# A change to a kernel

A Trainium2 kernel in Tile. Each change is traced through the code before it is run; then its result is given, and at the end why.

## The inputs

From the reference program:

~~~python
D_MODEL = 1024
BATCH = 1
SEQ = 512
DEPTH = 2
GRID_W = 64
CTX_LEN = 256
N_EVEN = (DEPTH + 1) // 2
N_ODD = DEPTH // 2
S5_WIDTH = D_MODEL // 2
S5_GROUP = 16
S5_GROUPS = S5_WIDTH // S5_GROUP
S5_STATE = 64
NA_WIDTH = D_MODEL - S5_WIDTH
NA_HEAD_DIM = 64
NA_HEADS = NA_WIDTH // NA_HEAD_DIM
NA_WIN_R = 8
NA_WIN_C = 16
IN_WIDTH = S5_WIDTH + 3 * NA_WIDTH
MIX_WIDTH = S5_WIDTH + NA_WIDTH
D_FF = 4 * D_MODEL
N_MOD = 6
EPS = 1e-6
NEG_INF = -1e30
kernel_name = 'hybrid_s5_natten_fnet_dit_trunk'
_drawn_inputs = setup_inputs
def setup_inputs(seed: int = 0) -> dict:
    key = jax.random.key(seed)
    ks = jax.random.split(key, 24)
    f32 = jnp.float32
    def nrm(k, shape, std):
        return jax.random.normal(k, shape, f32) * std
    G, P, H = S5_GROUPS, S5_STATE, S5_GROUP
    x = nrm(ks[0], (BATCH, SEQ, D_MODEL), 1.0)
    c = nrm(ks[1], (BATCH, D_MODEL), 1.0)
    ctx = nrm(ks[2], (BATCH, CTX_LEN, D_MODEL), 1.0)
    c_ctx = nrm(ks[3], (D_MODEL,), 1.0)
    w_mod = nrm(ks[4], (DEPTH, D_MODEL, N_MOD * D_MODEL), 0.5 * D_MODEL ** -0.5)
    b_mod = nrm(ks[5], (DEPTH, N_MOD * D_MODEL), 0.02)
    norm_g = 1.0 + nrm(ks[6], (DEPTH, 4, D_MODEL), 0.05)
    w_in = nrm(ks[7], (N_EVEN, D_MODEL, IN_WIDTH), D_MODEL ** -0.5)
    w_out_even = nrm(ks[8], (N_EVEN, MIX_WIDTH, D_MODEL), MIX_WIDTH ** -0.5)
    s5_lam_re = -0.5 + nrm(ks[9], (N_EVEN, 2, G, P), 0.01)
    s5_lam_im = math.pi * jnp.arange(P, dtype=f32) + nrm(ks[10], (N_EVEN, 2, G, P), 0.01)
    s5_log_dt = jax.random.uniform(ks[11], (N_EVEN, 2, G), f32, minval=math.log(1e-3), maxval=math.log(1e-1))
    s5_b_re = nrm(ks[12], (N_EVEN, 2, G, P, H), (2.0 * H) ** -0.5)
    s5_b_im = nrm(ks[13], (N_EVEN, 2, G, P, H), (2.0 * H) ** -0.5)
    s5_c_re = nrm(ks[14], (N_EVEN, 2, G, H, P), (2.0 * P) ** -0.5)
    s5_c_im = nrm(ks[15], (N_EVEN, 2, G, H, P), (2.0 * P) ** -0.5)
    s5_d = nrm(ks[16], (N_EVEN, S5_WIDTH), 1.0)
    s5_w_glu = nrm(ks[17], (N_EVEN, S5_WIDTH, S5_WIDTH), S5_WIDTH ** -0.5)
    na_rpb = nrm(ks[18], (N_EVEN, NA_HEADS, 2 * NA_WIN_R - 1, 2 * NA_WIN_C - 1), 0.1)
    w_fourier = nrm(ks[19], (N_ODD, D_MODEL, D_MODEL), D_MODEL ** -0.5)
    w_ff1 = nrm(ks[20], (DEPTH, D_MODEL, D_FF), D_MODEL ** -0.5)
    w_ff2 = nrm(ks[21], (DEPTH, D_FF, D_MODEL), D_FF ** -0.5)
    return {'x': x, 'c': c, 'ctx': ctx, 'c_ctx': c_ctx, 'w_mod': w_mod, 'b_mod': b_mod, 'norm_g': norm_g,
            'w_in': w_in, 'w_out_even': w_out_even, 's5_lam_re': s5_lam_re, 's5_lam_im': s5_lam_im,
            's5_log_dt': s5_log_dt, 's5_b_re': s5_b_re, 's5_b_im': s5_b_im, 's5_c_re': s5_c_re,
            's5_c_im': s5_c_im, 's5_d': s5_d, 's5_w_glu': s5_w_glu, 'na_rpb': na_rpb,
            'w_fourier': w_fourier, 'w_ff1': w_ff1, 'w_ff2': w_ff2}
def setup_inputs(seed=0):
    import zlib
    import numpy as np
    out = dict(_drawn_inputs(seed))
    spreads = {}
    factors = {'s5_lam_re': 8.0,
     's5_b_re': 3.148,
     's5_b_im': 3.249,
     's5_c_re': 3.163,
     's5_c_im': 3.212,
     'na_rpb': 8.0}
    for name, (base, spread) in spreads.items():
        noise = np.random.default_rng([zlib.crc32(name.encode()), seed]).standard_normal(out[name].shape)
        drawn = base * np.exp(spread * noise) if base else spread * noise
        out[name] = __import__('jax').numpy.asarray(drawn.astype(out[name].dtype))
    for name, factor in factors.items():
        out[name] = (out[name] * factor).astype(out[name].dtype)
    return out
~~~

## The kernel

This version passes the check below. Parts that the changes do not touch are left out, as marked.

~~~python
import math
from contextlib import ExitStack
import concourse.bass as bass
import concourse.tile as tile
from concourse import mybir
F32 = mybir.dt.float32
F32R = mybir.dt.float32r
U32 = mybir.dt.uint32
I32 = mybir.dt.int32
AF = mybir.ActivationFunctionType
ALU = mybir.AluOpType
AX = mybir.AxisListType
PSUM = bass.MemoryType.PSUM
DRAM = bass.MemoryType.DRAM
D = 1024
S = 512
# ... lines 17 to 19 left out
MULT, ADD, SUB, MAX, MIN = ALU.mult, ALU.add, ALU.subtract, ALU.max, ALU.min
# ... lines 21 to 24 left out
LN2B = math.log(2.0) - LN2A
TP1 = 6.28125
TP2 = 0.0019350051879882812
TP3 = 2.0 * math.pi - TP1 - TP2
class Weights:
# ... lines 30 to 33 left out
    def _tile(self, dt, tag, n0, n1):
        n = self.n[tag]
        self.n[tag] += 1
        pool = self.pools[tag][n % len(self.pools[tag])]
        t = pool.tile([128, self.SIZE], dt, tag=tag, name=f"{tag}{n}", bufs=self.pools[tag].count(pool))
        return t[:, 0:n0 * n1].rearrange("p (a b) -> p a b", a=n0)
    def raw(self, src, n0, n1):
        t = self._tile(F32, "wraw", n0, n1)
        if src is not None:
            self.nc.sync.dma_start(t, src)
# ... lines 44 to 56 stand in the diff
            self.nc.gpsimd.dma_start(t, src)
        return parts
def interleave(*gens):
    live = list(gens)
    while live:
        for g in list(live):
            for _ in range(g[1]):
# ... lines 64 to 68 left out
def chain(*gens):
    for g in gens:
        yield from g
def trunk(tc, I, out, dump=None):
    nc = tc.nc
    V, A, P, T, SY = nc.vector, nc.scalar, nc.gpsimd, nc.tensor, nc.sync
    es = ExitStack()
    def pool(name, bufs=1, side=None, space=None):
        if space is DRAM:
            return tc.tile_pool(name=name, bufs=bufs, space=space)
        kw = {} if space is None else {"space": space}
        return tc.tile_pool(name=name, bufs=bufs, side=side, reuse_waits="tile", **kw)
    def mm3(ps, lh, ll, rh, rl, start, stop):
        T.matmul(ps, lh, rh, start=start, stop=False)
        T.matmul(ps, lh, rl, start=False, stop=False)
        T.matmul(ps, ll, rh, start=False, stop=stop)
    with es:
        cst = es.enter_context(pool("cst"))
        sml = es.enter_context(pool("sml", bufs=4))
        drp = es.enter_context(pool("drp", space=DRAM))
        wp = es.enter_context(pool("wp", side="right"))
        bigp = es.enter_context(pool("bigp", side="right"))
        ps = es.enter_context(pool("ps", space=PSUM))
        W = Weights(nc, [wp, wp], [wp, wp])
        def ps_mm(nm="mm"):
# ... lines 94 to 101 stand in the diff
        SY.dma_start(K0, I["cst"])
        cT = K0[:, 0:16].rearrange("p (k c) -> p k c", c=2)
        bm1, bm0, ng = K0[:, 16:24], K0[:, 24:32], K0[:, 32:40]
        lam, ldt, sel = K0[:, 40:168].rearrange("p (c n) -> p c n", c=2), K0[:, 168:232], K0[0:4, 232:234]
        ident = cst.tile([128, 128], F32, name="ident")
# ... lines 107 to 112 stand in the diff
        P.memset(quart, 1 << 30)
        nidx = s5.tile([128, 98], I32, name="nidx")
        cs = cst.tile([128, 8, 2], F32, name="cs")
        csr = s5.tile([128, 8, 4], F32R, name="csr")
        A.activation(cs, cT, AF.Tanh, scale=0.5)
        V.tensor_scalar(cs, cs, 0.5, 0.5, MULT, ADD)
        V.tensor_tensor(cs, cs, cT, MULT)
        A.copy(csr[:, :, 0:2], cs)
        V.tensor_tensor(csr[:, :, 2:4], cs, csr[:, :, 0:2].bitcast(F32), SUB)
        def rstd(src, junk):
            ss = sml.tile([128, 1], F32, tag="ss", name="ss")
            A.activation(junk, src, AF.Square, accum_out=ss)
            ms = sml.tile([128, 1], F32, tag="ms", name="ms")
            P.tensor_scalar(ms, ss, 1.0 / D, EPS, MULT, ADD)
            r = sml.tile([128, 1], F32, tag="rstd", name="rstd")
            P.tensor_tensor(r, ms, mhalf, ALU.pow)
            return r
# ... lines 130 to 157 stand in the diff
        ch, cl = cc[:, 0], cc[:, 1]
        XY = s5.tile([128, 2, 64, 9], F32, name="XY")
        FK = s5.tile([128, 2, 64, 8], F32, name="FK")
        Fi = s5.tile([128, 32], I32, name="Fi")
        lam8 = s5.tile([128, 32], F32, name="lam8")
        dT = s5.tile([16, 32], F32, name="dT")
        def win(i):
            return W.pair(I["w_in"][0, :, i * 256:(i + 1) * 256].rearrange("(k p) n -> p k n", p=128), 8, 256)
        def proj(dst, wh, wl, xh, xl):
            for k in range(8):
                mm3(dst, wh[:, k], wl[:, k], xh[:, k], xl[:, k], k == 0, k == 7)
        stx = ExitStack()
        st1 = stx.enter_context(pool("st1"))
        wmp = stx.enter_context(pool("wmp", bufs=2))
        zp = stx.enter_context(pool("zp", bufs=2))
        def load_mod(k):
            wm = wmp.tile([128, 8, 2, 128], F32, tag="wm", name="wm")
            for s_, slot in enumerate((1, 0)):
                SY.dma_start(wm[:, :, s_], I["w_mod"][0, :, slot * D + k * 128: slot * D + (k + 1) * 128]
# ... lines 177 to 180 left out
        for t in range(6):
            src = I["xP"][t * 128:(t + 1) * 128] if t < 4 else I["ctx"][(t - 4) * 128:(t - 3) * 128]
            x_ = st1.tile([128, D], F32, name=f"xt{t}")
            (A if t % 2 else SY).dma_start(x_, src)
            xt.append(x_)
        wms[1] = load_mod(1)
        def cmul(dre, dim_, src, bre, bim, t1, t2):
            V.tensor_tensor(t1, src, bre, MULT)
            V.tensor_tensor(t2, src, bim, MULT)
            V.tensor_tensor(dre, t1[:, 0], t2[:, 1], SUB)
            V.tensor_tensor(dim_, t1[:, 1], t2[:, 0], ADD)
        with pool("s5t", side="right") as st:
# ... lines 193 to 219 left out
            nn, r, ab, sn, co = (small(n) for n in ("nn", "r", "ab", "sn", "co"))
# ... lines 221 to 277 left out
        Ac = s5.tile([128, 8, 2], F32, name="Ac")
        Bc = s5.tile([128, 8, 2], F32, name="Bc")
# ... lines 280 to 285 left out
        def mod_cols(k):
# ... lines 287 to 294 left out
            pg = ps_mm("gp")
# ... lines 296 to 313 left out
        for s_ in range(10):
# ... lines 315 to 318 left out
            if s_ >= 2:
                k = s_ - 2
                for mt in range(4):
                    wh, wl = wu[mt // 2]
                    cw = slice((mt % 2) * 128, (mt % 2) * 128 + 128)
# ... lines 324 to 334 left out
        for mt in range(4):
# ... lines 336 to 340 left out
            cw = slice((mt % 2) * 128, (mt % 2) * 128 + 128)
# ... lines 342 to 344 left out
        def qkv_gen():
            for grp in (4, 5, 6, 7, 2, 3):
                wh, wl = win(grp)
                kind = ("q", "k", "v")[grp // 2 - 1]
                half = grp % 2
                if kind in "qk":
                    for m in range(2):
                        mt = half * 2 + m
                        cw = slice(m * 128, m * 128 + 128)
# ... lines 354 to 365 left out
                else:
                    co = slice(half * 256, half * 256 + 256)
                    for t in range(4):
                        tk = slice(t * 128, (t + 1) * 128)
# ... lines 370 to 374 left out
                    for t in range(2):
                        tk = slice(t * 128, (t + 1) * 128)
# ... lines 377 to 443 left out
        def s5_scan(b):
# ... lines 445 to 472 left out
            def scan(z, dec):
                zf, df = z.rearrange("p c g n -> p c (g n)"), dec.rearrange("p g n -> p (g n)")
# ... lines 475 to 488 left out
            for d in range(2):
                rows = slice(d * 64, d * 64 + 64)
                cw = slice(2 * d, 2 * d + 64)
# ... lines 492 to 501 left out
            c0 = (b % 2) * 64
            A.copy(y8[:, :, c0:c0 + 64].rearrange("p t (g h) -> p t g h", g=4), py.rearrange("p g t h -> p t g h"))
            yield
            if b % 2:
                yt = ps_mm("yt").rearrange("p (t n) -> p t n", t=8)
                for t in range(8):
                    T.transpose(yt[:, t], y8[:, t], ident[0:64, 0:64])
                A.copy(gh[:, b // 2].rearrange("p (c r t) -> p t r c", c=8, r=8),
                       yt.rearrange("p t (r c) -> p t r c", r=8))
                yield
        def s5_gen():
            for b in range(8):
                yield from s5_scan(b)
                if b + 2 < 8:
                    yield from s5_params(b + 2)
        for b in range(2):
            for _ in s5_params(b):
                pass
        wd = drp.tile([8, 5, 8, 15, 8], F32, name="wd")
        for i in range(8):
            SY.dma_start(wd[i].rearrange("a h r c -> a (h r) c"),
                         bass.AP(I["rpb"].tensor, 7 - i, [[8, 5], [47, 120], [1, 8]]))
        interleave((s5_gen(), 1), (qkv_gen(), 1))
        sx.close()
        if dump:
            dump("y", gh)
            dump("qT", qT)
            dump("kT", kT)
        wp2 = es.enter_context(pool("wp2", side="right"))
        W.pools["whi"] = W.pools["wlo"] = [wp, wp, wp2]
# ... lines 532 to 538 stand in the diff
        ml = mixp.tile([128, 8, S], F32R, name="ml")
        nab = mx.enter_context(pool("nab"))
        RM = big("acc", F32, "RM")
        Rb = RM[:, 0:2048].rearrange("p (a h f) -> p a h f", a=4, h=8)
        for b in range(2):
            for r in range(8):
                p0 = b * 64 + r * 8
                SY.dma_start(Rb[p0:p0 + 8].rearrange("p a h f -> p (a h) f"),
                             wd[:, 1 - b:5 - b, :, 7 - r:15 - r].rearrange("i a h r c -> i (a h) (r c)"))
        msk = RM[:, 2048:2816].rearrange("p (v a f) -> p v a f", v=3, a=4)
        SY.dma_start(msk, I["mask"])
        Rv = Rb.rearrange("p a h f -> p h a f")
        N0, N1 = big("fh", F32, "N0"), big("fl", F32, "N1")
        bias = []
        for v, a0, na, bt in ((0, 1, 3, N0[:, 2048:3584]), (1, 0, 4, N0[:, 0:2048]), (2, 0, 3, N1[:, 0:1536])):
            bt = bt.rearrange("p (h n) -> p h n", h=8)
            P.tensor_tensor(bt.rearrange("p h (a f) -> p h a f", a=na), Rv[:, :, a0:a0 + na],
                            msk[:, v, None, a0:a0 + na].to_broadcast([128, 8, na, 64]), ADD)
            bias.append(bt)
# ... lines 558 to 560 left out
        def na_gen():
            cts = []
            for ct in range(4):
                if ct == 0:
                    slabs = [(0, 64, vl[0:64, 0]), (64, 128, vl[:, 1])]
                elif ct == 3:
# ... lines 567 to 569 left out
                bt = bias[0 if ct == 0 else 2 if ct == 3 else 1]
# ... lines 571 to 573 left out
            def scores(i):
                ct, h = divmod(i, 8)
                bt, nl, k0, _ = cts[ct]
# ... lines 577 to 585 left out
                nm = sml.tile([128, 1], F32, tag="nm", name="nm")
# ... lines 587 to 609 left out
            for i in range(38):
# ... lines 611 to 618 left out
                yield
        def glu_gen():
            gHL = big("acc", F32R, "gHL").rearrange("p (c k n) -> p c k n", c=2, k=4)
            gH, gL = gHL[:, 0], gHL[:, 1]
            for k in range(4):
                e1 = nab.tile([128, 512], F32, tag="e1", name="e1")
                e2 = ps_mm("e2")
# ... lines 626 to 629 left out
                A.activation(e2, e1, AF.Tanh, scale=math.sqrt(2.0 / math.pi))
                V.scalar_tensor_tensor(y, e2, 1.0, y, ADD, MULT)
                A.activation(y, y, AF.Copy, scale=0.25)
                split_to(gH[:, k], gL[:, k], y)
                yield
            wh, wl = W.pair(I["w_glu"].rearrange("(k p) n -> p k n", p=128), 4, 512)
            yield
            for m in range(4):
                pz = ps_mm("pz")
                for k in range(4):
                    mm3(pz, wh[:, k, m * 128:m * 128 + 128], wl[:, k, m * 128:m * 128 + 128], gH[:, k], gL[:, k],
                        k == 0, k == 3)
                tz = nab.tile([128, 512], F32, tag="e1", name="tz")
                A.activation(tz, pz, AF.Tanh)
# ... lines 644 to 659 stand in the diff
        mx.close()
        if dump:
            dump("mh", mh)
            dump("ml", ml)
        hp = es.enter_context(pool("hp"))
# ... lines 665 to 691 stand in the diff
        def act_tile(nm):
            return acts.tile([128, 514], F32R, tag="ah", name=nm + "h", bufs=6), \
                acts.tile([128, 514], F32R, tag="al", name=nm + "l", bufs=6)
        def small_tile(dt, nm):
            return acts.tile([128, 512], dt, tag="rl", name=nm, bufs=2)
        def load1(layer, c):
            return W.pair(I["w_ff1"][layer, :, c * 256:(c + 1) * 256].rearrange("(k p) n -> p k n", p=128), 8, 256)
        def load2(layer, p_, hf):
# ... lines 700 to 706 stand in the diff
                wh, wl = wo[2 * hf + k // 4]
# ... lines 708 to 736 stand in the diff
            acc = acc_tile("facc")
            act = {}
            def ff1(f, half=None):
                c = f // 2
                if c not in w1:
                    w1[c] = load1(layer, c)
# ... lines 743 to 751 stand in the diff
                rl = small_tile(F32, "rl")[:, 0:n1 - n0]
                A.activation(rl, pf, AF.Relu)
                A.activation(ah[:, n0:n1], rl, AF.Square)
                V.tensor_tensor(rl, rl, rl, MULT)
                V.tensor_tensor(al[:, n0:n1], rl, ah[:, n0:n1].bitcast(F32), SUB)
            def ff2(p_):
                ws = [load2(layer, p_, hf) for hf in range(2)]
                order = [(hf, t) for hf in range(2) for t in range(4)]
                if p_ == 7:
# ... lines 761 to 767 stand in the diff
                        mm3(pt, ah[:, tk], al[:, tk], ws[hf][0][:, j], ws[hf][1][:, j], j == 0, j == 3)
                    dst = acc[:, t, hf * 512:hf * 512 + 512]
                    if p_ == 0:
                        A.copy(dst, pt)
                    else:
                        V.tensor_tensor(dst, dst, pt, ADD)
                    if p_ == 7 and hf == 1:
                        residual(t, acc[:, t], G)
# ... lines 776 to 782 left out
            for p_ in range(8):
                if p_ < 7:
                    ff1(4 * p_ + 4)
                ff2(p_)
                for _ in range(5):
                    next(extra, None)
                if p_ < 7:
                    for f in range(3):
                        ff1(4 * p_ + 5 + f)
            for _ in extra:
                pass
# ... lines 794 to 859 stand in the diff
        SY.dma_start(hr.rearrange("t (o d) -> o t d", o=2), hd[257:512].rearrange("t (o d) -> o t d", o=2)[:, ::-1])
        stage1(3)
        WF = I["w_fourier"]
        wq = {}
        def stack3(src, o, hs, ls):
            n = src.shape[1]
            f = wkp.tile([128, 512], F32, tag="z", name="s3", bufs=2)
            P.memset(f[0:65], 0.0)
            rh = small_tile(F32R, "rh")[0:1, 0:n]
            A.copy(rh, src)
            for r in hs:
                A.copy(f[r:r + 1, 0:n], rh.bitcast(F32))
# ... lines 872 to 878 stand in the diff
            for o in range(2):
                SY.dma_start(wr[:, 2 * o:2 * o + 2], WF[o:512:2, cols].rearrange("(k p) n -> p k n", p=128))
            SY.dma_start(wv[1:128, 0], I["wfr"][1:255:2, cols])
# ... lines 882 to 888 stand in the diff
            V.tensor_tensor(wr, wr, wv, SUB)
            P.memset(wr[0:1, 0], 0.0)
# ... lines 891 to 918 stand in the diff
        SY.dma_start(h[:, 2], hd[128:256])
        SY.dma_start(h[:, 3], hr[127:255])
        oa = acc_tile("oa")
        def stage3(q, j):
            hi, lo, wn = wq[q]
            cols = slice(q * 256, q * 256 + 256)
            ka = slice(2 + j * 128, 130 + j * 128)
            kb = slice(258 + j * 128, 386 + j * 128)
            def cospart(dst, ks):
                for m_ in range(4):
                    mm3(dst, AB[m_][0][:, ks], AB[m_][1][:, ks], hi[:, m_], lo[:, m_], m_ == 0, False)
                T.matmul(dst, ny[:, ks], wn, start=False, stop=True)
            pq = ps_mm("pq")
            for m_ in range(4):
                mm3(pq[:, 0:256], AB[m_][0][:, kb], AB[m_][1][:, kb], hi[:, 4 + m_], lo[:, 4 + m_], m_ == 0, m_ == 3)
            qs = wkp.tile([128, 512], F32, tag="z", name="qs", bufs=2)[:, 0:256]
            A.copy(qs, pq[:, 0:256])
            pp = ps_mm("pp")
            cospart(pp[:, 0:256], ka)
            V.scalar_tensor_tensor(oa[:, 2 * j, cols], qs, -1.0, pp[:, 0:256], MULT, ADD)
            V.tensor_tensor(oa[:, 2 * j + 1, cols], qs, pp[:, 0:256], ADD)
            if j == 0:
# ... lines 941 to 973 stand in the diff
    a = {}
    a["xP"] = f(i["x"][0].reshape(8, 8, 8, D).transpose(1, 0, 2, 3).reshape(S, D))
    a["ctx"] = f(i["ctx"][0])
    a["w_mod"] = f(i["w_mod"])
    a["b_mod"] = f(i["b_mod"])
    a["norm_g"] = f(i["norm_g"])
    a["w_in"] = f(i["w_in"])
    a["ident"] = np.eye(128, dtype=np.float32)
    k0 = np.zeros((128, 234), np.float32)
    k0[:, 0:16] = np.stack([i["c"][0], i["c_ctx"]], -1).reshape(8, 128, 2).transpose(1, 0, 2).reshape(128, 16)
    k0[:, 16:24] = i["b_mod"][0, D:2 * D].reshape(8, 128).T
    k0[:, 24:32] = i["b_mod"][0, 0:D].reshape(8, 128).T
    k0[:, 32:40] = i["norm_g"][0, 0].reshape(8, 128).T
    k0[:, 40:104] = np.tile(i["s5_lam_re"][0].reshape(64, 64).T, (2, 1))
    k0[:, 104:168] = np.tile(i["s5_lam_im"][0].reshape(64, 64).T, (2, 1))
# ... lines 989 to 994 stand in the diff
    nidx = np.zeros((128, 98), np.int32)
    nidx[:, 0:66] = np.arange(66) - 1
    nidx[0:64, 66:98] = np.arange(32) - 32
    nidx[64:128, 66:98] = np.arange(32) + 64
    a["nidx"] = nidx
    a["rpb"] = f(np.pad(i["na_rpb"][0], ((0, 0), (0, 0), (8, 8))))
    cq = (8 * np.arange(2)[:, None, None] + np.arange(8)[None, None]) + np.zeros((2, 8, 8), int)
    ck = (8 * (np.arange(4)[:, None, None] - 1) + np.arange(8)[None, None]) + np.zeros((4, 8, 8), int)
    mk = np.zeros((128, 3, 256), np.float32)
    for v, ct in enumerate((0, 1, 3)):
        q, k = cq.reshape(-1, 1) + 16 * ct, ck.reshape(1, -1) + 16 * ct
        c0 = np.clip(q - 8, 0, 48)
        mk[:, v] = np.where((k >= c0) & (k < c0 + 16), 0.0, -1e30)
    a["mask"] = mk.reshape(128, 3, 4, 64)
# ... lines 1009 to 1011 left out
    def two_parts(t):
        t = t.astype(np.float32)
        m, e = np.frexp(t)
        hi = np.ldexp(np.rint(m * 4096.0) / 4096.0, e).astype(np.float32)
        return np.stack([hi, t - hi])
    def angle(p, q, n):
        return 2 * np.pi * ((p[:, None] * q[None]) % n) / n
    even, odd = 2 * np.arange(256), 2 * np.arange(256) + 1
# ... lines 1020 to 1023 left out
    td[:, 770:1026] = np.sin(angle(d, even, 1024))
    a["tabD"] = two_parts(td / 32.0)
    t = np.arange(512).reshape(8, 8, 8).transpose(1, 0, 2).reshape(-1)
# ... lines 1027 to 1031 left out
    al = np.zeros((1, 258), np.float32)
# ... lines 1033 to 1060 left out
~~~

## The check

Each version is built for the chip and then run in the instruction-level simulator with its race detector on. The run must end, and the outputs must be finite and agree with the reference within bounds. A version can fail by a data race, a semaphore race, a deadlock, NaN or inf, wrong values, a read of memory that it has not written, or a refusal by the build. The simulator fills memory that was never written with NaN and refuses most reads of bytes that still belong to an earlier tile. Tile gives a tile its slot at its first write; tiles of one tag take their slots in the order in which the code first writes them, while other ready work may be reordered; a deadlock over slots is found when the kernel is built. The race detector takes semaphore waits and drains, with what follows from them, as order. Queue order serves between TensorE's matmuls and transposes, except in the row-tile case below; on another engine it does not order a compute instruction's write after an earlier compute instruction's read, whatever the distance. It also counts as data races, when nothing orders them, two engines on one PSUM bank and 32-partition quadrant, reads included; two matmuls from different row tiles of one tiling mode into one bank and quadrant; and two Pool instructions in which different Q7 cores both read or both write the same 16 partitions, the cores being counted from each operand's start partition. A wait on an engine's compute instruction covers its earlier compute instructions. Most reads of SBUF or PSUM bytes last written under another tensor's name are refused, padding included.

## Change 1, to the kernel above

~~~diff
--- before.py
+++ after.py
@@ -44,13 +44,13 @@
         return t
     def slot(self, n0, n1):
         return self._tile(F32R, "whi", n0, n1), self._tile(F32R, "wlo", n0, n1)
-    def split(self, t, n0, n1):
-        hi, lo = self.slot(n0, n1)
+    def split(self, t, n0, n1, pair=None):
+        hi, lo = pair or self.slot(n0, n1)
         self.nc.scalar.copy(hi, t)
         self.nc.vector.tensor_tensor(lo, t, hi.bitcast(F32), SUB)
         return hi, lo
-    def pair(self, src, n0, n1):
-        return self.split(self.raw(src, n0, n1), n0, n1)
+    def pair(self, src, n0, n1, pair=None):
+        return self.split(self.raw(src, n0, n1), n0, n1, pair)
     def table(self, hi_lo, n0, n1):
         parts = self.slot(n0, n1)
         for t, src in zip(parts, hi_lo):
@@ -94,8 +94,8 @@
             return ps.tile([128, 512], F32, tag="mm", name=nm, bufs=6)
         def ps_t(nm="pt"):
             return ps.tile([128, 512], F32, tag="pt", name=nm, bufs=2)
-        def big(tag, dt, nm):
-            return bigp.tile([128, 4096], dt, tag=tag, name=nm)
+        def big(tag, dt, nm, n=4096):
+            return bigp.tile([128, n], dt, tag=tag, name=nm)
         sx = ExitStack()
         s5 = sx.enter_context(pool("s5", side="right"))
         K0 = s5.tile([128, 234], F32, name="K0")
@@ -107,6 +107,8 @@
         A.dma_start(ident, I["ident"])
         ones = cst.tile([128, 128], F32, name="ones")
         P.memset(ones, 1.0)
+        vec = cst.tile([128, 6, 8], F32, name="vec")
+        A.dma_start(vec, I["vec"])
         mhalf = cst.tile([128, 1], F32, name="mhalf")
         P.memset(mhalf, -0.5)
         quart = s5.tile([128, 1], I32, name="quart")
@@ -130,28 +132,44 @@
         def split_to(hi, lo, src):
             A.copy(hi, src)
             V.tensor_tensor(lo, src, hi.bitcast(F32), SUB)
-        def gemv_row(p, layer, slot, dst, norm, plus):
+        def gemv_sum(p, layer, slot, bias):
             acc = p.tile([128, D], F32, tag="gacc", name="gacc", bufs=1)
-            P.memset(acc, 0.0)
-            SY.dma_start(acc[0:1], I["b_mod"][layer:layer + 1, slot * D:(slot + 1) * D])
+            if bias:
+                P.memset(acc, 0.0)
+                SY.dma_start(acc[0:1], I["b_mod"][layer:layer + 1, slot * D:(slot + 1) * D])
             for k2 in range(4):
                 w = W.raw(I["w_mod"][layer, k2 * 256:(k2 + 1) * 256, slot * D:(slot + 1) * D]
                           .rearrange("(k p) n -> p k n", p=128), 2, D)
                 for j in range(2):
-                    V.scalar_tensor_tensor(acc, w[:, j], cs[:, 2 * k2 + j, 0:1], acc, MULT, ADD)
+                    cw = cs[:, 2 * k2 + j, 0:1]
+                    if bias or k2 or j:
+                        V.scalar_tensor_tensor(acc, w[:, j], cw, acc, MULT, ADD)
+                    else:
+                        V.tensor_scalar(acc, w[:, j], cw, None, MULT)
                 yield
-            if norm is not None:
-                SY.dma_start(dst, I["norm_g"][layer, norm:norm + 1].to_broadcast([128, D]))
+            return acc
+        def gemv_row(p, layer, slot, dst, norm, plus):
+            acc = yield from gemv_sum(p, layer, slot, True)
+            SY.dma_start(dst, I["norm_g"][layer, norm:norm + 1].to_broadcast([128, D]))
             for hf in range(2):
                 pg = ps_t("grow")
                 cols = slice(hf * 512, hf * 512 + 512)
                 T.matmul(pg, ones, acc[:, cols], start=True, stop=True)
-                if norm is None:
-                    A.copy(dst[:, cols], pg)
-                elif plus:
+                if plus:
                     V.scalar_tensor_tensor(dst[:, cols], pg, 1.0, dst[:, cols], ADD, MULT)
                 else:
                     V.tensor_tensor(dst[:, cols], pg, dst[:, cols], MULT)
+            yield
+        def gemv_cols(p, layer, slot, dst, b, g):
+            acc = yield from gemv_sum(p, layer, slot, False)
+            pg = ps_t("gcol")
+            for k in range(8):
+                T.matmul(pg[:, 2 * k:2 * k + 2], acc[:, k * 128:k * 128 + 128], ones[:, 0:2], start=True, stop=True)
+            if g is None:
+                V.tensor_tensor(dst, pg[:, 0:16:2], vec[:, b], ADD)
+            else:
+                V.scalar_tensor_tensor(dst, pg[:, 0:16:2], 1.0, vec[:, b], ADD, ADD)
+                V.tensor_tensor(dst, dst, vec[:, g], MULT)
             yield
         lh, ll = (big(t, F32R, n).rearrange("p (k n) -> p k n", k=8) for t, n in (("fh", "lh"), ("fl", "ll")))
         cc = big("acc", F32R, "cc").rearrange("p (c k n) -> p c k n", c=2, k=8)
@@ -532,7 +550,8 @@
         rowp = es.enter_context(pool("rowp", side="right"))
         def row(tag, nm):
             return rowp.tile([128, D], F32, tag=tag, name=nm)
-        G1, A2, B2 = row("ra", "G1"), row("rc", "A2"), row("rd", "B2")
+        G1 = row("ra", "G1")
+        A2, B2, A4, B4 = (rowp.tile([128, 8], F32, name=n) for n in ("A2", "B2", "A4", "B4"))
         mixx = ExitStack()
         mixp = mixx.enter_context(pool("mixp", side="right"))
         mh = mixp.tile([128, 8, S], F32R, name="mh")
@@ -644,16 +663,16 @@
                 V.scalar_tensor_tensor(tz, tz, 1.0, gh[:, m], ADD, MULT)
                 split_to(mh[:, m], ml[:, m], tz)
                 yield
-        def wout(i):
+        def wout(i, pair=None):
             hf, kk = divmod(i, 2)
             return W.pair(I["w_out"][kk * 512:kk * 512 + 512, hf * 512:hf * 512 + 512]
-                          .rearrange("(k p) n -> p k n", p=128), 4, 512)
+                          .rearrange("(k p) n -> p k n", p=128), 4, 512, pair)
         wo = {}
         def side_gen():
             yield from gemv_row(nab, 0, 2, G1, 1, False)
-            yield from gemv_row(nab, 0, 4, A2, 2, True)
-            yield from gemv_row(nab, 0, 3, B2, None, False)
-            for i in range(2):
+            yield from gemv_cols(nab, 0, 4, A2, 0, 4)
+            yield from gemv_cols(nab, 0, 3, B2, 1, None)
+            for i in range(3):
                 wo[i] = wout(i)
                 yield
         interleave((na_gen(), 2), (glu_gen(), 1), (side_gen(), 1))
@@ -665,27 +684,30 @@
         h = hp.tile([128, 4, D], F32, name="h")
         wkp = es.enter_context(pool("wkp"))
         def wide(nm):
-            return wkp.tile([128, D], F32, tag="rt", name=nm, bufs=3)
+            return wkp.tile([128, D], F32, tag="rt", name=nm, bufs=4)
         def residual(t, src, G):
             tm = wide("tm")
             V.scalar_tensor_tensor(tm, src, rstd(src, tm), G, MULT, MULT)
             V.tensor_tensor(h[:, t], h[:, t], tm, ADD)
-        def normed(t, Ar, Br):
+        def normed(t):
             m = wide("m")
-            V.scalar_tensor_tensor(m, h[:, t], rstd(h[:, t], m), Ar, MULT, MULT)
-            V.tensor_tensor(m, m, Br, ADD)
+            V.tensor_scalar(m, h[:, t], rstd(h[:, t], m), None, MULT)
             return m
-        def to_cols(t, n, hi, lo):
-            tk = slice(t * 128, t * 128 + 128)
-            for half in range(2):
-                pt = ps_t("ptn").rearrange("p (j n) -> p j n", j=4)
-                for j in range(4):
-                    k = half * 4 + j
-                    T.transpose(pt[:, j], n[:, k * 128:(k + 1) * 128], ident)
-                ks = slice(half * 4, half * 4 + 4)
-                split_to(hi[:, ks, tk], lo[:, ks, tk], pt)
-        def pair_tiles(name):
-            return [big(t, F32R, name + t).rearrange("p (k n) -> p k n", k=8) for t in ("fh", "fl")]
+        def halves(t):
+            return t.rearrange("p (c n) -> p c n", c=2)[:, :, 0:2048].rearrange("p c (k n) -> p c k n", k=8)
+        def to_cols(i, ns, Ac, Bc, hi, lo):
+            for k0 in range(0, 8, 2):
+                pt = ps_t("ptn").rearrange("p (j n) -> p j n", j=2)
+                for j in range(2):
+                    k = k0 + j
+                    for t in range(2):
+                        T.transpose(pt[:, j, t * 128:t * 128 + 128], ns[2 * i + t][:, k * 128:(k + 1) * 128], ident)
+                for j in range(2):
+                    k = k0 + j
+                    z = wkp.tile([128, 512], F32, tag="z", name="z", bufs=2)[:, 0:256]
+                    A.activation(hi[:, i, k], pt[:, j], AF.Identity, bias=Bc[:, k:k + 1], scale=Ac[:, k:k + 1])
+                    A.activation(z, hi[:, i, k].bitcast(F32), AF.Identity, bias=Bc[:, k:k + 1], scale=-1.0)
+                    V.scalar_tensor_tensor(lo[:, i, k], pt[:, j], Ac[:, k:k + 1], z, MULT, ADD)
         def acc_tile(name):
             return big("acc", F32, name).rearrange("p (t d) -> p t d", t=4)
         acts = None
@@ -700,7 +722,10 @@
             return W.pair(I["w_ff2"][layer, p_ * 512:(p_ + 1) * 512, hf * 512:(hf + 1) * 512]
                           .rearrange("(k p) n -> p k n", p=128), 4, 512)
         om = acc_tile("om")
-        fh, fl = pair_tiles("f0")
+        f0 = [big(t, F32R, "f0" + t, 4104) for t in ("fh", "fl")]
+        wox = ExitStack()
+        woe = wox.enter_context(pool("woe"))
+        wo[3] = wout(3, [woe.tile([128, 4, 512], F32R, name=n) for n in ("woh", "wol")])
         def wout_mm(t, hf):
             pt = ps_mm("po")
             for k in range(8):
@@ -708,29 +733,27 @@
                 tk = slice(t * 128, t * 128 + 128)
                 mm3(pt, mh[:, k, tk], ml[:, k, tk], wh[:, k % 4], wl[:, k % 4], k == 0, k == 7)
             A.copy(om[:, t, hf * 512:hf * 512 + 512], pt)
-        for t in range(4):
-            wout_mm(t, 0)
-            if t < 1:
-                wo[2] = wout(2)
-        wo[3] = wout(3)
-        for t in range(4):
-            SY.dma_start(h[:, t], I["xP"][t * 128:(t + 1) * 128])
+        fh, fl = halves(f0[0]), halves(f0[1])
         ns = {}
         w1 = {}
         for t in range(4):
-            wout_mm(t, 1)
-            if t == 2:
+            SY.dma_start(h[:, t], I["xP"][t * 128:(t + 1) * 128])
+        for t, hf in ((0, 0), (1, 0), (0, 1), (1, 1), (2, 0), (2, 1), (3, 0), (3, 1)):
+            wout_mm(t, hf)
+            if hf:
+                residual(t, om[:, t], G1)
+                ns[t] = normed(t)
+                if t == 1:
+                    to_cols(0, ns, A2, B2, fh, fl)
+            if (t, hf) == (3, 0):
                 w1[0] = load1(0, 0)
-            residual(t, om[:, t], G1)
-            ns[t] = normed(t, A2, B2)
-            if t:
-                to_cols(t - 1, ns[t - 1], fh, fl)
+        wox.close()
         mixx.close()
         acts = es.enter_context(pool("acts", side="right"))
         rw = es.enter_context(pool("rw"))
-        A1r, B1r = (rw.tile([128, D], F32, name=n) for n in ("A1r", "B1r"))
+        A1r = rw.tile([128, D], F32, name="A1r")
         G2 = rw.tile([128, D], F32, tag="rb", name="G2")
-        G3, A4, B4 = row("ra", "G3"), row("rc", "A4"), row("rd", "B4")
+        G3 = row("ra", "G3")
         if dump:
             dump("h0a", h)
         def mlp(layer, fh, fl, w1, G, late, extra, done, tail):
@@ -743,9 +766,11 @@
                 wh, wl = w1[c]
                 c0 = (f % 2) * 128
                 n0, n1 = (0, S) if half is None else (half * 256, half * 256 + 256)
+                hv_ = slice(0, 2) if half is None else slice(half, half + 1)
                 pf = ps_mm("pf")[:, 0:n1 - n0]
+                po = pf.rearrange("p (c n) -> p c n", n=256)
                 for k in range(8):
-                    mm3(pf, wh[:, k, c0:c0 + 128], wl[:, k, c0:c0 + 128], fh[:, k, n0:n1], fl[:, k, n0:n1], k == 0, k == 7)
+                    mm3(po, wh[:, k, c0:c0 + 128], wl[:, k, c0:c0 + 128], fh[:, hv_, k], fl[:, hv_, k], k == 0, k == 7)
                 if f not in act:
                     act[f] = act_tile("a")
                 ah, al = act[f]
@@ -761,7 +786,7 @@
                     tail()
                     order = [(hf, t) for t in range(4) for hf in range(2)]
                 for hf, t in order:
-                    pt = ps_mm("pff")
+                    pt = ps_t("pff") if p_ == 7 and t else ps_mm("pff")
                     for j in range(4):
                         ah, al = act[p_ * 4 + j]
                         tk = slice(t * 128, t * 128 + 128)
@@ -794,66 +819,73 @@
         hd = drp.tile([S, D], F32, name="hd")
         hr = drp.tile([255, D], F32, name="hr")
         hv = hd.rearrange("(r c i) d -> c r i d", c=8, i=8)
-        alt = wkp.tile([128, 258], F32, name="alt")
+        alt = rw.tile([1, 258], F32R, name="alt")
+        x256 = rw.tile([128, 2, 4], F32R, name="x256")
+        Bq = rw.tile([128, 5], F32, name="Bq")
         fo = {}
         def tables():
-            SY.dma_start(alt, I["alt"].to_broadcast([128, 258]))
-            fo["D"] = W.table([I["tabD"][c].rearrange("(k p) n -> p k n", p=128) for c in range(2)], 2, 1026)
+            al = wkp.tile([128, 512], F32, tag="z", name="al", bufs=2)[0:1, 0:258]
+            SY.dma_start(al, I["alt"])
+            A.copy(alt, al)
             fo["S"] = W.table([I["tabS"][c].rearrange("(k p) n -> p k n", p=128) for c in range(2)], 4, 514)
-            fo["G"] = pair_tiles("G")
+            fo["f"] = [big(t, F32R, "f1" + t, 4104) for t in ("fh", "fl")]
+        def fold_cols(q, E, m):
+            V.tensor_tensor(E[:, 1:512], m[:, 1:512], m[:, 1023:512:-1], ADD)
+            for i, op in enumerate((ADD, SUB)):
+                V.tensor_tensor(q[:, i, 1:256], E[:, 1:256], E[:, 511:256:-1], op)
+                V.tensor_tensor(q[:, i, 0:1], m[:, 0:1], m[:, 512:513], op)
+        def gemv_fold(p):
+            acc = yield from gemv_sum(p, 1, 0, True)
+            q, E = wide("qb").rearrange("p (c n) -> p c n", c=4), wide("Eb")
+            fold_cols(q, E, acc)
+            pg = ps_t("gfold")
+            for e in range(4):
+                T.matmul(pg[:, 2 * e:2 * e + 2], q[:, e // 2, (e % 2) * 128:(e % 2) * 128 + 128], ones[:, 0:2],
+                         start=True, stop=True)
+            A.activation(Bq[:, 0:4], pg[:, 0:8:2], AF.Copy, scale=math.sqrt(512.0))
+            T.matmul(pg[0:1, 8:10], E[:, 256:257], ones[:, 0:2], start=True, stop=True)
+            A.activation(Bq[0:1, 4:5], pg[0:1, 8:9], AF.Copy, scale=math.sqrt(512.0))
+            yield
         def fold(t):
             for b in range(2):
                 SY.dma_start(hv[2 * t + b], h[b * 64:b * 64 + 64, t])
-            m = normed(t, A1r, B1r)
+            m = wide("m")
+            V.scalar_tensor_tensor(m, h[:, t], rstd(h[:, t], m), A1r, MULT, MULT)
             eo = wide("eo").rearrange("p (c n) -> p c n", c=2)
-            V.tensor_tensor(eo[:, 0, 1:512], m[:, 1:512], m[:, 1023:512:-1], ADD)
+            q = wide("q4").rearrange("p (i n) -> p i n", i=4)
+            fold_cols(q, eo[:, 0], m)
             V.tensor_tensor(eo[:, 1, 1:512], m[:, 1:512], m[:, 1023:512:-1], SUB)
-            e256 = sml.tile([128, 1], F32, tag="e256", name="e256")
-            A.copy(e256, eo[:, 0, 256:257])
-            q = wide("q4").rearrange("p (i n) -> p i n", i=4)
-            for i, (c, op) in enumerate(((0, ADD), (0, SUB), (1, ADD), (1, SUB))):
-                V.tensor_tensor(q[:, i, 1:256], eo[:, c, 1:256], eo[:, c, 511:256:-1], op)
-            V.tensor_tensor(q[:, 0, 0:1], m[:, 0:1], m[:, 512:513], ADD)
-            V.tensor_tensor(q[:, 1, 0:1], m[:, 0:1], m[:, 512:513], SUB)
+            for i, op in enumerate((ADD, SUB)):
+                V.tensor_tensor(q[:, 2 + i, 1:256], eo[:, 1, 1:256], eo[:, 1, 511:256:-1], op)
             A.copy(q[:, 2, 0:1], eo[:, 1, 256:257])
             P.memset(q[:, 3, 0:1], 0.0)
-            fo[t] = q, e256
+            split_to(x256[:, 0, t:t + 1], x256[:, 1, t:t + 1], eo[:, 0, 256:257])
+            cw = slice(t * 1024, t * 1024 + 1024)
+            split_to(fo["f"][0][:, cw], fo["f"][1][:, cw], q.rearrange("p i n -> p (i n)"))
         def stage1(t):
-            q, e256 = fo[t]
-            Gh, Gl = fo["G"]
-            Th, Tl = fo["D"]
-            ab = []
-            for i in range(2):
-                eh = small_tile(F32R, "eh").rearrange("p (j n) -> p j n", j=4)
-                el = wkp.tile([128, 512], F32R, tag="z", name="el", bufs=2).rearrange("p (j n) -> p j n", j=4)
-                pt = ps_t("ptf").rearrange("p (j n) -> p j n", j=4)
-                for j in range(4):
-                    T.transpose(pt[:, j], q[:, 2 * i + j // 2, (j % 2) * 128:(j % 2) * 128 + 128], ident)
-                split_to(eh, el, pt)
-                ab += [(eh[:, 0:2], el[:, 0:2]), (eh[:, 2:4], el[:, 2:4])]
-            def tr(dst, a, c0, c1):
-                for k in range(2):
-                    mm3(dst, ab[a][0][:, k], ab[a][1][:, k], Th[:, k, c0:c1], Tl[:, k, c0:c1], k == 0, k == 1)
-            pg = ps_mm("pg")
-            tr(pg[:, 0:258], 0, 0, 258)
-            gt = wkp.tile([128, D], F32, tag="gacc", name="gt")[:, 0:258]
-            V.scalar_tensor_tensor(gt, alt, e256, pg[:, 0:258], MULT, ADD)
-            split_to(Gh[:, t, 0:256], Gl[:, t, 0:256], gt[:, 0:256])
-            pg = ps_mm("pg")
-            tr(pg[:, 0:256], 1, 258, 514)
-            split_to(Gh[:, t, 256:512], Gl[:, t, 256:512], pg[:, 0:256])
-            pg = ps_mm("pg")
-            tr(pg[:, 0:256], 3, 770, 1026)
-            tr(pg[:, 256:512], 2, 514, 770)
-            split_to(Gh[:, 4 + t], Gl[:, 4 + t], pg)
-            split_to(Gh[:, 4 + t, 0:1], Gl[:, 4 + t, 0:1], gt[:, 256:257])
+            Th, Tl = fo["S"]
+            if t == 0:
+                fo["P"] = [ps_mm("pst") for _ in range(5)]
+                for p_ in fo["P"]:
+                    V.memset(p_, 0.0)
+            ps4, nq = fo["P"][0:4], fo["P"][4]
+            def tr(dst, l, c0, c1):
+                T.matmul(dst, l[0], Th[:, t, c0:c1], start=False, stop=False)
+                T.matmul(dst, l[0], Tl[:, t, c0:c1], start=False, stop=False)
+                T.matmul(dst, l[1], Th[:, t, c0:c1], start=False, stop=(t == 3))
+            for e in range(8):
+                l = [f[:, t * 1024 + e * 128:t * 1024 + e * 128 + 128] for f in fo["f"]]
+                tr(ps4[e // 2][:, (e % 2) * 256:(e % 2) * 256 + 256], l, *((2, 258) if e < 4 else (258, 514)))
+                if e < 4:
+                    tr(nq[:, 264 + 2 * e:266 + 2 * e], l, 0, 2)
+            tr(nq[0:1, 0:258], [x256[:, c, t:t + 1] for c in range(2)], 0, 258)
         def done0(t):
             if t:
                 stage1(t - 1)
             fold(t)
-        mlp(0, fh, fl, w1, G2, lambda: to_cols(3, ns[3], fh, fl), chain(
-            gemv_row(wkp, 0, 5, G2, 3, False), gemv_row(wkp, 1, 1, A1r, 0, True), gemv_row(wkp, 1, 0, B1r, None, False),
-            gemv_row(wkp, 1, 2, G3, 1, False), gemv_row(wkp, 1, 4, A4, 2, True), gemv_row(wkp, 1, 3, B4, None, False)),
+        mlp(0, fh, fl, w1, G2, lambda: to_cols(1, ns, A2, B2, fh, fl), chain(
+            gemv_row(rw, 0, 5, G2, 3, False), gemv_row(rw, 1, 1, A1r, 0, True), gemv_fold(rw),
+            gemv_row(rw, 1, 2, G3, 1, False), gemv_cols(rw, 1, 4, A4, 2, 5), gemv_cols(rw, 1, 3, B4, 3, None)),
             done0, tables)
         if dump:
             dump("h0b", h)
@@ -872,7 +904,7 @@
             for r in ls:
                 V.tensor_tensor(f[r:r + 1, 0:n], src, rh.bitcast(F32), SUB)
             A.copy(o, f[0:65, 0:n])
-        def mapw(q):
+        def mapw(q, pair=None):
             cols = slice(q * 256, q * 256 + 256)
             t = W.raw(None, 8, 256)
             wr, wv = t[:, 0:4], t[:, 4:8]
@@ -882,7 +914,7 @@
             SY.dma_start(wv[:, 1], I["wfr"][255:511:2, cols])
             SY.dma_start(wv[:, 2:4], I["wfr"][0:511:2, cols].rearrange("(k p) n -> p k n", p=128))
             P.memset(wv[0:1, 0], 0.0)
-            hi, lo = W.slot(8, 256)
+            hi, lo = pair or W.slot(8, 256)
             ws = wide("ws").rearrange("p (k n) -> p k n", k=4)
             V.tensor_tensor(ws, wr, wv, ADD)
             split_to(hi[:, 0:4], lo[:, 0:4], ws)
@@ -891,28 +923,51 @@
             split_to(hi[:, 4:8], lo[:, 4:8], wr)
             w5 = small_tile(F32, "w5")[0:1, 0:256]
             SY.dma_start(w5, WF[512:513, cols])
-            wn = wkp.tile([65, 256], F32R, tag="wn", name="wn", bufs=2)
+            wn = rw.tile([65, 256], F32R, tag="wn", name="wn", bufs=2)
             stack3(w5, wn, (0, 64), (32,))
             wq[q] = hi, lo, wn
+        fo["D"] = W.table([I["tabD"][c].rearrange("(k p) n -> p k n", p=128) for c in range(2)], 2, 1026)
+        mapw(0)
+        ps4, nq = fo["P"][0:4], fo["P"][4]
+        PE_ = [f[:, 0:1032].rearrange("p (e n) -> p e n", e=4) for f in fo["f"]]
+        PS_ = [f[:, 1032:2056].rearrange("p (e n) -> p e n", e=4) for f in fo["f"]]
+        for i in range(2):
+            pe = ps4[i].rearrange("p (e n) -> p e n", e=2)
+            V.tensor_tensor(pe[:, :, 0], pe[:, :, 0], Bq[:, 2 * i:2 * i + 2], ADD)
+            split_to(PE_[0][:, 2 * i:2 * i + 2, 2:258], PE_[1][:, 2 * i:2 * i + 2, 2:258], pe)
+        split_to(PE_[0][:, :, 0:2], PE_[1][:, :, 0:2], nq[:, 264:272].rearrange("p (e n) -> p e n", e=4))
+        V.tensor_tensor(nq[0:1, 2:3], nq[0:1, 2:3], Bq[0:1, 4:5], ADD)
+        p2 = [a[0:1, 0:258] for a in act_tile("p2")]
+        split_to(p2[0], p2[1], nq[0:1, 0:258])
+        for i in range(2):
+            split_to(PS_[0][:, 2 * i:2 * i + 2], PS_[1][:, 2 * i:2 * i + 2],
+                     ps4[2 + i].rearrange("p (e n) -> p e n", e=2))
+        mapw(1, [f[:, 2056:4104].rearrange("p (k n) -> p k n", k=8) for f in fo["f"]])
+        Th, Tl = fo["D"]
+        def feat(dst, X, e0, c0, n, row):
+            for k in range(2):
+                mm3(dst, Th[:, k, c0:c0 + n], Tl[:, k, c0:c0 + n], X[0][:, e0 + k], X[1][:, e0 + k],
+                    k == 0, k == 1 and not row)
+            if row:
+                T.matmul(dst, alt[:, c0:c0 + n], p2[0], start=False, stop=False)
+                T.matmul(dst, alt[:, c0:c0 + n], p2[1], start=False, stop=True)
         AB = []
-        Gh, Gl = fo["G"]
-        Th, Tl = fo["S"]
-        mapw(0)
         for m_ in range(4):
             ah, al = act_tile("ab")
-            ls = slice(m_ * 128, m_ * 128 + 128)
-            for c, c0, c1 in ((0, 0, 258), (1, 258, 514)):
-                pa = ps_mm("pa")[:, 0:c1 - c0]
-                for t in range(4):
-                    mm3(pa, Gh[:, 4 * c + t, ls], Gl[:, 4 * c + t, ls], Th[:, t, c0:c1], Tl[:, t, c0:c1], t == 0, t == 3)
-                split_to(ah[:, c0:c1], al[:, c0:c1], pa)
+            even, c = m_ < 2, (m_ % 2) * 128
+            pa = ps_mm("pa")[:, 0:258]
+            feat(pa, PE_, 0 if even else 2, c if even else 258 + c, 128, even)
+            split_to(ah[:, 0:258], al[:, 0:258], pa)
+            pa = ps_mm("pa")[:, 0:256]
+            feat(pa, PS_, 2 if even else 0, (770 if even else 514) + c, 128, False)
+            split_to(ah[:, 258:514], al[:, 258:514], pa)
             AB.append((ah, al))
         pn = ps_mm("pn")[0:1, 0:258]
-        for t in range(4):
-            mm3(pn, Gh[:, 4 + t, 0:1], Gl[:, 4 + t, 0:1], Th[:, t, 0:258], Tl[:, t, 0:258], t == 0, t == 3)
-        ny = wkp.tile([65, 258], F32R, name="ny")
+        feat(pn, PE_, 0, 256, 1, True)
+        ny = rw.tile([65, 258], F32R, name="ny")
         stack3(pn, ny, (0, 32), (64,))
-        mapw(1)
+        mapw(2)
+        mapw(3)
         SY.dma_start(h[:, 0], hd[0:128])
         SY.dma_start(h[0:1, 1], hd[256:257])
         SY.dma_start(h[1:128, 1], hr[0:127])
@@ -941,33 +996,28 @@
                 p2 = ps_mm("p2")[0:2, 0:256]
                 cospart(p2, slice(0, 2))
                 A.copy(oa[0:1, 1, cols], p2[0:1])
-        stage3(0, 0)
-        stage3(0, 1)
-        mapw(2)
-        stage3(1, 0)
-        stage3(1, 1)
-        mapw(3)
-        fh, fl = pair_tiles("f1")
+        fh, fl = halves(fo["f"][0]), halves(fo["f"][1])
         ns, w1 = {}, {}
-        for j in range(2):
-            stage3(2, j)
-            stage3(3, j)
-            if j == 0:
+        for q in range(4):
+            stage3(q, 0)
+        for q in range(4):
+            stage3(q, 1)
+            if q == 0:
                 w1[0] = load1(1, 0)
-            for t in (2 * j, 2 * j + 1):
-                residual(t, oa[:, t], G3)
-                ns[t] = normed(t, A4, B4)
-        for t in range(2):
-            to_cols(t, ns[t], fh, fl)
+            if q < 2:
+                residual(q, oa[:, q], G3)
+                ns[q] = normed(q)
+            if q == 1:
+                to_cols(0, ns, A4, B4, fh, fl)
+        for t in range(2, 4):
+            residual(t, oa[:, t], G3)
+            ns[t] = normed(t)
         if dump:
             dump("h1a", h)
-        def late1():
-            for t in range(2, 4):
-                to_cols(t, ns[t], fh, fl)
         def put(t):
             SY.dma_start(out[t * 128:t * 128 + 128], h[:, t])
         G4 = rw.tile([128, D], F32, tag="rb", name="G4")
-        mlp(1, fh, fl, w1, G4, late1, gemv_row(wkp, 1, 5, G4, 3, False), put, lambda: None)
+        mlp(1, fh, fl, w1, G4, lambda: to_cols(1, ns, A4, B4, fh, fl), gemv_row(rw, 1, 5, G4, 3, False), put, lambda: None)
 def prepare(i):
     import numpy as np
     f = np.ascontiguousarray
@@ -989,6 +1039,9 @@
     k0[:, 168:232] = i["s5_log_dt"][0].reshape(1, 64)
     k0[0:4, 232:234] = np.tile(np.eye(2), (2, 1))
     a["cst"] = k0
+    vec = [i["b_mod"][l, sl * D:(sl + 1) * D] for l, sl in ((0, 4), (0, 3), (1, 4), (1, 3))]
+    vec += [i["norm_g"][0, 2], i["norm_g"][1, 2]]
+    a["vec"] = f(np.stack(vec).reshape(6, 8, 128).transpose(2, 0, 1))
     bc = np.stack([i["s5_b_re"][0], i["s5_b_im"][0],
                    i["s5_c_re"][0].transpose(0, 1, 3, 2), i["s5_c_im"][0].transpose(0, 1, 3, 2)])
     a["s5bc"] = f(bc.reshape(4, 2, 8, 4, 64, 16).transpose(4, 2, 0, 1, 3, 5))
~~~

### Trace

1. Hunks in order.
 - `split`, `pair`: optional destination pair.
 - `big`: width argument; tags "fh" and "fl" become 4104 wide.
 - `vec`: new constant [128,6,8].
 - `gemv_sum`, `gemv_row`, `gemv_cols`: shared sum, column form through `ps_t`.
 - `A2, B2, A4, B4` become [128,8] in `rowp`.
 - `wout` takes a pair; `side_gen` loads wo[0..2]; wo[3] goes to pool `woe`.
 - "rt" goes from 3 to 4 buffers; `normed`, `halves`, `to_cols` are new forms with scale and bias on columns.
 - The wout loop is reordered; `rw` takes `alt`, `x256`, `Bq`, `gacc`, `wn`, `ny`.
 - `ff1` reads two halves; `pff` uses "pt" for p_ == 7 and t > 0.
 - `gemv_fold`, `fold`, `stage1`: time transform first, in five held "mm" tiles.
 - `mapw` takes a pair; all four `mapw` calls come before `stage3`, whose loops become j-outer.
 - `prepare`: `vec`.

2. `gemv_sum`: without bias, the first trip (k2 = 0, j = 0) writes acc by `V.tensor_scalar(acc, w[:, j], cw, None, MULT)`, so no byte is read unwritten. `gemv_cols` puts eight [128,2] results in columns 0..15, each a complete start/stop group. A later start clears bits, not data, as the Trainium skill's PSUM page states. `pg[:, 0:16:2]` gives 8 columns, matching `vec[:, b]`. vec order in `prepare` is (0,4),(0,3),(1,4),(1,3), then two norms; calls use b = 0,1,2,3 and g = 4,5. Indices agree.

3. Weight slots around wout. Let w_glu take number n. wo[0..2] take n+1..n+3; with the list `[wp, wp, wp2]`, n+3 falls in w_glu's pool. `glu_gen` makes 9 yields while `side_gen` reaches wo after 15, so w_glu's reads stand earlier. `load1(0, 0)` is n+4, in wo[0]'s pool, and is issued after `wout_mm(3, 0)`, the last reader of wo[0]. Closed by `if (t, hf) == (3, 0):`. `woe` is the innermost left pool when `wox.close()` runs.

4. Does `to_cols` compute the right low part? hi = A·pt + B rounded, z = B − hi, lo = A·pt + z. The sum is exact up to rounding. `halves` gives strides of 2052 with 2048 used; `fh[:, hv_, k]` is [128,2,256] and `po` has the same shape. Half 0 needs tokens 0 and 1, written by `to_cols(0, ...)`; half 1 comes from the late call. The lines that place the late call are left out.

5. "rt" in the wout loop: worst live set is m0, tm1, m1, then m2, tm3, m3. Four slots hold it. In `fold`: tm, m, eo, q, again four at most.

6. `stage1` holds five of the six "mm" slots from `done0(1)` on. From t = 1 `pff` uses `ps_t`, so no other "mm" tile is wanted until the five are read. They are all read by `split_to` into `PE_`, `PS_` and `p2`, before the first `pa`. The matmuls use start=False onto `V.memset(p_, 0.0)`; the PSUM page lists memset to zero with no first flag as a sound idiom on trn2. A set bit adds to zero and a clear bit overwrites, so both give the same value.

7. Transform algebra. e = 0..3 take cosine columns 2:258, with columns 0:2 in `nq[:, 264:272]`; e = 4..7 take 258:514. `feat` pairs even sine with 770 and `e0` = 2, odd sine with 514 and `e0` = 0, matching the old `tr(…, 3, 770, 1026)` and `tr(…, 2, 514, 770)`. Row 0 of the m_ = 0 sine part changes, but its weight is zero by `P.memset(wr[0:1, 0], 0.0)`. The shift enters only the zero frequency, column 2, through `Bq`. Some table lines are left out, so its scale of sqrt(512) cannot be compared there.

8. Extras of layer 0: six generators at 5 steps each are 30, and 7 trips of 5 steps finish them by p_ = 6. A1r and Bq are ready before `fold(0)`.

9. Overlay of `fo["f"]`: PE_ 0:1032, PS_ 1032:2056, wq[1] 2056:4104. `to_cols(0)` overwrites 0:2048 after the `feat` reads, and wq[1] is last read by `stage3(1, 1)`, which stands before the late `to_cols(1)`. Closed by the order in the loop. For "whi": S is N, D N+1, mapw(0) N+2, mapw(2) N+3 in S's pool, mapw(3) N+4 in D's pool, `load1(1, 0)` N+5 in mapw(0)'s pool after `stage3(0, 1)`. All have their earlier readers above them.

10. Are the other buffers of `mapw` deep enough for four calls in a row? `wn = rw.tile([65, 256], F32R, tag="wn", name="wn", bufs=2)` has two slots. The old order was mapw(0), mapw(1), stage3(0,·), mapw(2), stage3(1,·), mapw(3), so two were enough. Now:
 - mapw(0) writes wn0 into slot 0 and mapw(1) writes wn1 into slot 1.
 - mapw(2) must write wn2 by `A.copy(o, f[0:65, 0:n])`; it needs wn0 released.
 - wn0 is read by `T.matmul(dst, ny[:, ks], wn, start=False, stop=True)` in stage3(0,0) and again in stage3(0,1).
 - mapw(3) likewise needs wn1 released, by stage3(1,1).

11. Could reordering let stage3(0,0) and stage3(0,1) run ahead of the blocked copy? Tag "z" has two slots. `f = wkp.tile([128, 512], F32, tag="z", name="s3", bufs=2)` in stack3 for q = 2 is written by `P.memset(f[0:65], 0.0)` and stays held until its copy into wn2. The one for q = 3 holds the other slot until its copy into wn3. `qs` of stage3(0,0) is also tag "z" and is first written after these two, so `A.copy(qs, pq[:, 0:256])` gets no slot.

12. Do the matmuls that read wn0 need qs? Not directly, so "mm" must be counted. stage3(0,0) writes pq (held for the qs copy), pp (held for `V.scalar_tensor_tensor(oa[:, 2 * j, cols], qs, …)`) and, as j = 0, p2, whose copy into `oa[0:1, 1, cols]` follows the qs sum into the same bytes. That is three held. stage3(1,0) holds three more: six of six. stage3(2,0) cannot get its pq, and stage3(0,1) stands behind it in the same tag. So wn0's last read never runs, wn2 is never written, "z" stays full and qs never starts. The cycle closes on every schedule that keeps tag order.

13. Remaining places. `put` and `gemv_row(rw, 1, 5, …)` come after the cycle. A total of SBUF cannot be formed, since the contents of several pools and SIZE are left out; `woe` is the only large short-lived addition. `alt` with K = 1 starts at partition 0, so it adds no second row tile in the bank.

14. Ranking: the slot cycle of steps 10 to 12 is certain and independent of timing; nothing earlier shows a firm fault. The forecast is a deadlock over slots of "wn", carried through "z" and "mm", found when the kernel is built.

Verdict before the run: it deadlocks (chance of passing: 3 in 100).

### Result

The version deadlocked.

~~~text
DeadlockException: Deadlock detected!
Tile qs_6982 (needed by I-6983, InstTensorCopy from kernel.py::990) is waiting for a slot of tag 'z' of pool 'wkp' (bufs=2); all of that tag's slots are held by s3_6927, s3_6955.
Tile whi49_7186 (needed by I-7188, InstTensorCopy from kernel.py::49) is waiting for a slot of tag 'whi' of pool 'wp' (bufs=2); all of that tag's slots are held by whi46_6741, whi48_6942.
Tile wn_6926 (needed by I-6934, InstTensorCopy from kernel.py::906) is waiting for a slot of tag 'wn' (without tag= or offset=, a tile's tag is its name) of pool 'rw' (bufs=2); all of that tag's slots are held by wn_6753, wn_6796.
Tile wraw87_7711 (needed by I-7712, InstDMACopy from kernel.py::43) is waiting for a slot of tag 'wraw' of pool 'wp' (bufs=2); all of that tag's slots are held by wraw85_7184, wraw86_7521.
Tile pq_7061 (needed by I-7062, InstMatmult from kernel.py::82) is waiting for a slot of tag 'mm' of pool 'ps' (bufs=6); all of that tag's slots are held by p2_7000, p2_7046, pp_6984, pp_7030, pq_6969, pq_7015.
Tile whi50_7523 (needed by I-7525, InstTensorCopy from kernel.py::49) is waiting for a slot of tag 'whi' of pool 'wp2' (bufs=1); all of that tag's slots are held by whi47_6914.
If the tiles on a line above must be live at the same time, raise bufs= for their tag or give some of them another tag.
  line 1103, in kernel: with tile.TileContext(nc, schedule_with_timeline_sim=True) as tc:
~~~

## Trying a fix

Steps 10 to 12 found this. `wn_6926` waits on `wn_6753` and `wn_6796`; `s3_6927` and `s3_6955` bar `qs_6982`; six "mm" tiles bar `pq_7061`. The "whi" and "wraw" waits follow. In the written order four `wn` are live at once; one spare "ah"/"al" pair holds them without new space.

~~~diff
--- before.py
+++ after.py
@@ -893,4 +893,5 @@
         stage1(3)
         WF = I["w_fourier"]
+        wnp = act_tile("wn")
         wq = {}
         def stack3(src, o, hs, ls):
@@ -924,5 +925,5 @@
             w5 = small_tile(F32, "w5")[0:1, 0:256]
             SY.dma_start(w5, WF[512:513, cols])
-            wn = rw.tile([65, 256], F32R, tag="wn", name="wn", bufs=2)
+            wn = wnp[q // 2][0:65, (q % 2) * 256:(q % 2) * 256 + 256]
             stack3(w5, wn, (0, 64), (32,))
             wq[q] = hi, lo, wn
~~~

Each `wn` gets its own 256 columns, so `stack3` no longer waits for `stage3`, "z" drains and `qs` can start. The pair, `p2` and four `ab` pairs make six of six in "ah" and "al"; layer 1 takes slots only after their readers. No space is added. What remains is a fault the deadlock hid: the zeroed PSUM accumulation, the sqrt(512) scale, or the "f1" overlay. Chance of passing: 77 in 100.

The patched version stopped with an error in the simulator.

~~~text
RuntimeError: I-6421: start=False matmul into pst_6411 outside an open accumulation group in that PSUM bank (none started, already stopped, or the data belongs to another group): missing start=True?
~~~

### A second try, on top of the first

The first fault is gone: the build no longer deadlocks, and a fault that it hid now shows. `I-6421` is a `start=False` matmul into `pst_6411`, one of the five tiles that `stage1(0)` takes. The change fills them by `V.memset(p_, 0.0)`, which opens no accumulation group, and no `tr` matmul has `start=True`. Moreover `stop=(t == 3)` ends the group at the first region of a bank, while `tr` still accumulates into other regions there. A start on each region would clear the bits of its neighbours' partial sums. A repair can open each bank once, over all its columns, and close it once. A zero stationary operand against 512 finite columns of `Th` does both: start before the first `tr`, stop after the last.

~~~diff
--- before.py
+++ after.py
@@ -865,13 +865,16 @@
         def stage1(t):
             Th, Tl = fo["S"]
+            if t in (0, 3):
+                zr = small_tile(F32R, "zr")[:, 0:128]
+                A.activation(zr, Th[:, 0, 0:128].bitcast(F32), AF.Copy, scale=0.0)
             if t == 0:
                 fo["P"] = [ps_mm("pst") for _ in range(5)]
                 for p_ in fo["P"]:
-                    V.memset(p_, 0.0)
+                    T.matmul(p_, zr, Th[:, t, 0:512], start=True, stop=False)
             ps4, nq = fo["P"][0:4], fo["P"][4]
             def tr(dst, l, c0, c1):
                 T.matmul(dst, l[0], Th[:, t, c0:c1], start=False, stop=False)
                 T.matmul(dst, l[0], Tl[:, t, c0:c1], start=False, stop=False)
-                T.matmul(dst, l[1], Th[:, t, c0:c1], start=False, stop=(t == 3))
+                T.matmul(dst, l[1], Th[:, t, c0:c1], start=False, stop=False)
             for e in range(8):
                 l = [f[:, t * 1024 + e * 128:t * 1024 + e * 128 + 128] for f in fo["f"]]
@@ -880,4 +883,7 @@
                     tr(nq[:, 264 + 2 * e:266 + 2 * e], l, 0, 2)
             tr(nq[0:1, 0:258], [x256[:, c, t:t + 1] for c in range(2)], 0, 258)
+            if t == 3:
+                for p_ in fo["P"]:
+                    T.matmul(p_, zr, Th[:, t, 0:512], start=False, stop=True)
         def done0(t):
             if t:
~~~

Every `tr` matmul now falls between one full-bank start and one full-bank stop, and the added products are zero. `zr` borrows an "rl" slot, free once the `ff1` work ends, so no space is added. The open questions are whether the simulator accepts the one-partition writes to `nq` inside the group, and whether the scale in `Bq`, the `x256` operand and the later overlays are right, since none of these has yet run. Chance of passing: 77 in 100.

The patched version passed the check.

The passing run confirms the two patches together, in the simulator only and not on a chip. The first patched run had already shown the deadlock gone with the `act_tile("wn")` pair. The second patch only quiets the check: on trn2 the memset form gives the same sums. It adds ten matmuls and two activations that write `zr`, and takes out five memsets, while the time-first order and the j-outer loops stay. No run tested the moved `stop` alone.

## Why change 1 failed

The deciding rule for the deadlock is that a tag has `bufs` slots, and tiles of one tag are first written in code order. Before the change two `wn` slots served, because `mapw(2)` followed both `stage3(0, …)` calls and `mapw(3)` followed both `stage3(1, …)` calls.

The second fault has another rule, which the simulator's message gives: a `start=False` matmul written as here needs an open accumulation group in its PSUM bank, and a memset opens none. The old `stage1` kept to it, since each of its regions went through `mm3` with `start` at k == 0 and `stop` at k == 1, and one region ended before the next began.

This rule is stricter than the chip's. The Trainium skill's PSUM page allows a memset to zero with no first flag on any matmul on trn2, so at that place only the checker objects.

On a chip. The build stops while the instructions are being ordered, so no program exists and nothing reaches a chip.

The trace in hindsight. Steps 10 to 12 decided the first result, and they hold. Step 9's weight-slot order agrees with whi46 to whi49.

Steps 4 and 7 rested partly on left-out lines, for the late call and the tables; the patched version keeps the printed lines that they examine, which settles them for the check. It also settles that the space step 13 could not total is enough, with `wn` moved out of `rw`.

Step 6 is right about the memset idiom on trn2, but the check refuses it. Before the run it should also have been asked whether each `start=False` matmul falls inside a group that a `start=True` opened. The ranking in step 14 found no firm fault before step 10 for that reason.

To carry over. When a change moves all producers of a tagged tile ahead of consumers that used to alternate with them, count the tiles live at once against `bufs`, then follow the blocked producer's scratch tags (here "z") and the consumers' PSUM tag to see whether the releasing read can still run. Separately, for this check, find for each `start=False` matmul written as here the `start=True` that opened its bank's group, and see that no `stop` has closed it since; a build failure hides what the simulator refuses. On trn2 itself a bank set to zero, with no first flag on any matmul, is sound too.
